# A change to a kernel

A Trainium2 kernel in raw Bass for eight cores. Each change is traced through the code before it is run; then its result is given, and at the end why.

## The inputs

From the reference program:

~~~python
D_MODEL = 1024
BATCH = 8
SEQ = 2048
DEPTH = 1
DEC_BATCH = 128
DEC_SEQ = 4
PAST_LEN = 16384
PAGE_SIZE = 128
D_MIX = D_MODEL
HEAD_DIM = 64
D_ATTN = D_MIX // 2
N_HEADS = D_ATTN // HEAD_DIM
N_KV_HEADS = 2
N_REP = N_HEADS // N_KV_HEADS
D_KV = N_KV_HEADS * HEAD_DIM
D_SSM = D_MIX - D_ATTN
SSM_GROUP = 16
N_SSM_GROUPS = D_SSM // SSM_GROUP
SSM_STATE = 64
WINDOW = 128
BLOCK = WINDOW
NUM_BUCKETS = 32
MAX_DISTANCE = 128
D_FF = 2816
D_IN = D_ATTN + 2 * D_KV + D_SSM
RMS_EPS = 1e-6
NEG_INF = -1e30
DT_MIN = 0.001
DT_MAX = 0.1
kernel_name = 'hymba_swa_sink_s5_macaron_step'
def setup_inputs(seed: int = 0) -> dict:
    key = jax.random.key(seed)
    ks = iter(jax.random.split(key, 40))
    f32 = jnp.float32
    def nrm(shape, scale):
        return jax.random.normal(next(ks), shape, f32) * scale
    w_buf = min(WINDOW, PAST_LEN)
    L, G, P, C = DEPTH, N_SSM_GROUPS, SSM_STATE, SSM_GROUP
    inp = {}
    inp['x_prompt'] = nrm((BATCH, SEQ, D_MODEL), 1.0)
    inp['x_sample'] = nrm((DEC_BATCH, DEC_SEQ, D_MODEL), 1.0)
    inp['cache_k'] = nrm((L, DEC_BATCH, w_buf, N_KV_HEADS, HEAD_DIM), 1.0)
    inp['cache_v'] = nrm((L, DEC_BATCH, w_buf, N_KV_HEADS, HEAD_DIM), 1.0)
    inp['state_ssm_re'] = nrm((L, DEC_BATCH, G, P), 0.3)
    inp['state_ssm_im'] = nrm((L, DEC_BATCH, G, P), 0.3)
    inp['rel_bias'] = nrm((NUM_BUCKETS, N_HEADS), 0.5)
    inp['ffn1_norm'] = 1.0 + nrm((L, D_MODEL), 0.01)
    inp['ffn1_w_gate'] = nrm((L, D_MODEL, D_FF), D_MODEL ** -0.5)
    inp['ffn1_w_up'] = nrm((L, D_MODEL, D_FF), D_MODEL ** -0.5)
    inp['ffn1_w_down'] = nrm((L, D_FF, D_MODEL), D_FF ** -0.5)
    inp['mix_norm'] = 1.0 + nrm((L, D_MODEL), 0.01)
    inp['w_in'] = nrm((L, D_MODEL, D_IN), D_MODEL ** -0.5)
    inp['sinks'] = nrm((L, N_HEADS), 0.5)
    inp['log_dt'] = jax.random.uniform(next(ks), (L, G), f32, math.log(DT_MIN), math.log(DT_MAX))
    inp['a_re'] = -0.5 + nrm((L, G, P), 0.01)
    inp['a_im'] = math.pi * jnp.arange(P, dtype=f32) + nrm((L, G, P), 0.01)
    inp['b_re'] = nrm((L, G, P, C), (2.0 * C) ** -0.5)
    inp['b_im'] = nrm((L, G, P, C), (2.0 * C) ** -0.5)
    inp['c_re'] = nrm((L, G, C, P), (2.0 * P) ** -0.5)
    inp['c_im'] = nrm((L, G, C, P), (2.0 * P) ** -0.5)
    inp['d_skip'] = nrm((L, D_SSM), 0.5)
    inp['w_glu'] = nrm((L, D_SSM, D_SSM), D_SSM ** -0.5)
    inp['b_glu'] = nrm((L, D_SSM), 0.01)
    inp['w_out'] = nrm((L, D_MIX, D_MODEL), D_MIX ** -0.5)
    inp['ffn2_norm'] = 1.0 + nrm((L, D_MODEL), 0.01)
    inp['ffn2_w_gate'] = nrm((L, D_MODEL, D_FF), D_MODEL ** -0.5)
    inp['ffn2_w_up'] = nrm((L, D_MODEL, D_FF), D_MODEL ** -0.5)
    inp['ffn2_w_down'] = nrm((L, D_FF, D_MODEL), D_FF ** -0.5)
    inp['final_norm'] = 1.0 + nrm((D_MODEL,), 0.01)
    return inp
~~~

## The kernel

This version passes the check below. Parts that the changes do not touch are left out, as marked.

~~~python
import contextlib
import numpy as np
import concourse.bass as bass
import concourse.mybir as mybir
from concourse.ap import AP as _AP
from concourse.bass_utils import run_bass_kernel_spmd
F32 = mybir.dt.float32
BF16 = mybir.dt.bfloat16
I32 = mybir.dt.int32
AF = mybir.ActivationFunctionType
ALU = mybir.AluOpType
NCORES = 8
D = 1024
KC = 8
DFF = 2816
NJ = 22
NJH = 11
SEQ = 2048
NS = 64
NT = SEQ + NS
TT = [(0, 512), (512, 512), (1024, 384), (1408, 384), (1792, 320)]
BLK_TILE = [0, 0, 0, 0, 1, 1, 1, 1, 2, 2, 2, 3, 3, 3, 4, 4, 4]
HALF = [[0, 1], [2, 3, 4]]
HBASE = [0, 1024]
HLEN = [1024, 1088]
HN = 256
NXB = 8
NOWN = 5
EPS = 1e-6
NEG = -30000.0
TWO_PI = 2.0 * np.pi
GELU_K = 1.0 / 0.044715
GELU_S = float(np.sqrt(2.0 / np.pi) * 0.044715)
GATE_BANK = (0, 1, 4)
UP_BANK = (2, 3, 5)
class Sig:
    def __init__(self, sem, step):
        self.sem = sem
        self.step = step
        self.n = 0
        self.at = {}
    def __call__(self, key):
        self.n += self.step
        if self.at.setdefault(key, self.n) != self.n:
            raise ValueError("two instructions signal %r" % (key,))
        return self.sem, self.step
class Signals:
    ENGINE = ('const', 'sqa', 'sqd', 'mp', 'mhi', 'mlo', 'ms', 'ln', 'rstd', 'row', 'gate', 'up', 'silu', 'prod', 'down', 'res',
# ... lines 49 to 53 left out
    def __init__(self, nc, es):
        self.nc, self.es = nc, es
        self.every = []
        self.dmas = {}
        (self.const, self.sqa, self.sqd, self.mp, self.mhi, self.mlo, self.ms, self.ln, self.rstd, self.row, self.gate, self.up, self.silu, self.prod,
         self.down, self.res, self.proj, self.uev, self.qev, self.kev, self.vproj, self.vev, self.kvo, self.score,
         self.pexp, self.pv, self.den, self.lnd, self.rden, self.attn, self.z, self.ssm, self.xz, self.y, self.gsq,
         self.gpoly, self.gtanh, self.gel, self.turned, self.sz, self.sxb, self.supd, self.sst, self.sy, self.sgsq,
         self.sgpoly, self.sgtanh, self.sgel, self.sput, self.glu, self.glut, self.gated, self.outp, self.ssc, self.ssx,
         self.ssv, self.sden, self.slnd, self.srden, self.satt, self.setd, self.seta, self.fm, self.kin, self.clear,
         self.phase, self.sine, self.warm) = [self.add(n, 1) for n in self.ENGINE]
    def add(self, name, step):
        sig = Sig(self.es.enter_context(self.nc.semaphore("s_" + name)), step)
        self.every.append(sig)
        return sig
    def dma(self, name):
        if name not in self.dmas:
            self.dmas[name] = self.add("d_" + name, 16)
        return self.dmas[name]
    def rewind(self):
        for sig in self.every:
            sig.n = 0
class Count:
    def matmul(self, *a, **k):
        return self
# ... lines 79 to 81 left out
    def __init__(self, e):
        self.e = e
        self.counting = isinstance(e, Count)
        self.upto = {}
    def wait_ge(self, sig, key):
        if self.counting:
            return
        v = sig.at[key]
        if self.upto.get(sig, 0) < v:
            self.upto[sig] = v
            self.e.wait_ge(sig.sem, v)
    def after(self, toks):
        for sig, key in toks:
            self.wait_ge(sig, key)
class Stream:
    def __init__(self, gen, rate):
        self.gen = gen
        self.rate = rate
        self.credit = 0.0
        self.done = False
# ... lines 102 to 115 left out
    def drain(self):
        while not self.done:
            self.pump(1e9)
def xb_block(pr, ydone):
    return pr >= NXB and ydone < (pr - NXB) // 4 + 1
class Mem:
    def __init__(self, nc, es):
        self.nc, self.es = nc, es
        self.dram = {}
        self.io()
        self.alloc()
    def din(self, name, shape, dt=F32):
        self.dram[name] = self.nc.dram_tensor(name, list(shape), dt, kind="ExternalInput").ap()
    def dout(self, name, shape, dt=F32):
        self.dram[name] = self.nc.dram_tensor(name, list(shape), dt, kind="ExternalOutput").ap()
    def sb(self, name, shape, dt):
        return self.es.enter_context(self.nc.sbuf_tensor(name, list(shape), dt))
    def io(self):
# ... lines 134 to 167 left out
        self.scr = self.nc.dram_tensor("scr_f", [8, 2, 256], F32).ap()
        self.bzd = self.nc.dram_tensor("scr_bz", [4, 32, 4, 4, 256], BF16).ap()
        self.ud = self.nc.dram_tensor("scr_u", [2, 4, 4, 32, 4, 272], BF16).ap()
        self.kd = self.nc.dram_tensor("scr_k", [4, 32, 4, 4, 32], BF16).ap()
        self.tabd = self.nc.dram_tensor("scr_tab", [8, 128, 2, 2, HN], F32).ap()
    def alloc(self):
# ... lines 174 to 193 left out
        self.turn = sb("turn_s", [128, 2, 16], F32)
# ... lines 195 to 199 left out
        self.ident = sb("ident_s", [128, 128], BF16)
        self.ones1 = sb("ones1_s", [128, 64], BF16)
        self.BTsc = sb("BTsc_s", [128, 2, 16, 4, 4], BF16)
# ... lines 203 to 211 left out
        self.ps = [self.es.enter_context(nc.psum_tensor("ps%d" % i, [128, 512], F32))[:] for i in range(6)]
        y = self.es.enter_context(nc.psum_tensor("psy", [128, 1024], F32))
# ... lines 214 to 218 left out
        self.pT = [self.sgt[:, 256 * i:256 * i + 256].bitcast(BF16) for i in range(4)]
# ... lines 220 to 228 left out
        self.vtok = m[:, 11904:14080].rearrange("p (b n) -> p b n", n=128)
# ... lines 230 to 232 left out
        at = self.aT[:, 5 * 1088:5 * 1088 + 6144]
# ... lines 234 to 255 left out
        self.cV = self.BzR[:].rearrange("p a b r g q -> p (a b r g q)")[:, 0:2048].rearrange("p (b n) -> p b n", n=128)
        S = self.hB[:, :].bitcast(F32)
# ... lines 258 to 261 left out
        R = self.R = self.mix[:, :].bitcast(F32)
# ... lines 263 to 293 left out
    def hs(self, kc, ti):
        hf = 0 if ti < 2 else 1
        t0, n = TT[ti]
        return self.h3[hf][:, kc, t0 - HBASE[hf]:t0 - HBASE[hf] + n]
    def as_(self, jj, ti):
        hf = 0 if ti < 2 else 1
        t0, n = TT[ti]
        return self.a3[:, jj, t0 - HBASE[hf]:t0 - HBASE[hf] + n]
    def xpart(self, ap, ti, k0, nk, o=0, n=None):
        t0, nt = TT[ti]
        n = nt if n is None else n
        return ap[:, KC * t0 + k0 * nt:KC * t0 + (k0 + nk) * nt].rearrange("p (k n) -> p k n", k=nk)[:, :, o:o + n]
    def xs(self, kc, ti, o=0, n=None):
        return self.xpart(self.xT[:, :], ti, kc, 1, o, n)[:, 0, :]
    def weight(self, buf, n):
        if buf[0] == 'ring':
            return self.wf[buf[1]][:, 0:n]
        if buf[0] == 'spare':
            return self.wm[:, 0:n]
        return self.mix[:, 1408 * buf[1]:1408 * buf[1] + n]
    def wslice(self, item):
        d = self.dram
        if item[0] == 'gu':
            return d["wgu%d" % (item[1] + 1)][item[2]].rearrange("p g k n -> p (g k n)"), 2048
        return d["wd%d" % (item[1] + 1)][item[2], item[3]].rearrange("p j n -> p (j n)"), NJH * 128
NORM_ST = (0, 2, 3, 5)
def xtok(S, st, kc, ti, o=0):
    if st == 0:
        return S.dma("x%d%d" % (ti, kc // 2 * 2 if ti == 0 else kc // 4 * 4)), 0
    return S.res, (st, kc, ti, o if st == 5 else 0)
def sqtok(S, gi, kc, ti, o=0):
    return (S.sqd if gi == 0 and ti < 2 and kc % 2 else S.sqa), (gi, kc, ti, o)
class Plan:
    def __init__(self, S, pace):
        self.S = S
        self.pace = pace
        self.steps = []
        self.bank = [[] for _ in range(8)]
# ... lines 332 to 358 left out
    def add(self, *step):
        self.steps.append(step)
    def wload(self, after=()):
        if self.nxt < len(self.items):
            m, i = self.nxt, self.ring_next % 3
            self.nxt += 1
            self.ring_next += 1
            self.add('wload', m, ('ring', i), self.items[m], list(self.ring[i]) + list(after))
            self.ready.append((('ring', i), (self.S.dma('wf%d' % i), m)))
    def wload_spare(self, after):
        m = self.nxt
        self.nxt += 1
        self.add('wload', m, ('spare',), self.items[m], list(after))
        self.ready.append((('spare',), (self.S.dma('spare'), m)))
    def wload_own(self, c):
        self.add('wload', 'own%d' % c, ('mix', c), ('d', 1, 1, c), [self.mixed_end])
        self.w_own[c] = (('mix', c), (self.S.dma('wl%d' % c), 'own%d' % c))
    def wfree(self, buf, tok):
        if buf[0] == 'spare':
            self.wm = [[tok], [tok]]
            return
        self.ring[buf[1]] = [tok]
        self.wload()
    def load_x(self, ti, k0, nk, after=()):
        self.add('x', ti, k0, nk, list(after))
        return self.S.dma("x%d%d" % (ti, k0)), 0
    def square(self, gi, kc, ti, eng='act', o=0, n=None):
        self.add('sq', gi, kc, ti, eng, o, TT[ti][1] if n is None else n, list(self.hfree[0 if ti < 2 else 1]))
    def squares_now(self, ti):
        for kc in range(KC):
            self.square(0, kc, ti, 'dve' if kc % 2 else 'act')
    def norm_now(self, gi, ti, bank):
        for _ in self.norm_fin(gi, ti, bank):
            pass
    def norm_fin(self, gi, ti, bank, o=0, n=None, split=False):
        S = self.S
# ... lines 395 to 402 left out
        self.bank[bank] = [(S.ln, (gi, ti, o))]
# ... lines 404 to 408 left out
    def norm_first_b(self):
        for ti in HALF[1]:
            for kc in range(KC):
                self.square(0, kc, ti)
                yield 0.7 * TT[ti][1] / 512.0
        for i, ti in enumerate(HALF[1]):
            yield from self.norm_fin(0, ti, 6 + i % 2)
    def final_gen(self, half):
        for i, ti in enumerate(HALF[half]):
            yield None
            yield from self.final_tile(ti, 6 + i % 2, split=True)
    def final_tile(self, ti, bank, o=0, n=None, split=False):
        n = TT[ti][1] if n is None else n
        kc = 0
        for c in self.norm_fin(3, ti, bank, o, n, split):
            if c is not None:
                kc += 1
                if kc % 2 == 0:
                    self.add('y_out', ti, o, n, kc - 2)
            yield c
    def ffn(self, f, half, pre=None, last=False):
        S = self.S
        tiles = HALF[half]
# ... lines 432 to 490 left out
    def down(self, f, half, h, c, ti, wt, b, o=0, n=None):
        n = TT[ti][1] if n is None else n
        st = 1 + h + 3 * f
        key = (st, c, ti, o)
        self.add('down', key, (f, half, h), wt, b, n, self.bank[b])
        self.bank[b] = [(self.S.res, key)]
# ... lines 497 to 517 left out
    def main(self):
        S = self.S
# ... lines 520 to 621 left out
    def setup_gen(self):
        S = self.S
# ... lines 624 to 636 left out
    def tabs_gen(self):
        S = self.S
        self.add('phase_first')
        for it in range(8):
            self.add('phase', it)
            yield None
            for i, c in enumerate((0.8, 0.8, 0.7, 0.7)):
                self.add('sine', it, i)
                yield c
        self.add('turn')
        self.hfree[1] = [(S.dma('tabo%d' % i), it) for i, it in ((0, 6), (1, 7), (2, 5))]
        self.tabs_out = list(self.hfree[1])
    def inproj(self, half):
        S = self.S
        tiles = HALF[half]
# ... lines 652 to 657 left out
        gs = []
# ... lines 659 to 670 left out
        if len(tiles) > 2:
            g = self.norm_fin(1, tiles[2], 6, split=True)
            next(g)
            gs.append(g)
# ... lines 675 to 677 left out
        def group(what, i, ti, ev):
            nonlocal cnt
            b = bk[cnt % len(bk)]
            cnt += 1
            key = (half, what, i, ti)
            self.add('proj', key, b, self.bank[b])
            self.bank[b] = [(ev, key)]
            return S.proj, key
        for i, ti in enumerate(tiles):
            if i == 1:
                bk = [4, 5, 6, 7]
# ... lines 689 to 721 left out
    def attention(self, half):
        S = self.S
        pt = [list(self.sg[0]), list(self.sg[1])]
        def scores(n, s, bk=2):
            self.add('score', half, n, s, bk, [self.bank[bk], self.bank[bk + 1]], pt[s])
            self.bank[bk] = [(S.pexp, (n, s, 0))]
            self.bank[bk + 1] = [(S.pexp, (n, s, 1))]
        def pv(n):
            self.add('pv', n, self.bank[6] + self.bank[7])
            pt[0] = pt[1] = [(S.pv, n)]
        def den(n):
            self.add('den', n, self.rt[0])
            self.bank[6] = self.bank[7] = self.rt[0] = [(S.attn, n)]
        first = 8 * half
# ... lines 736 to 738 left out
        for n in range(first + 1, first + 8):
            pv(n - 1)
            scores(n, 0)
            den(n - 1)
            yield None
            self.add('att', half, n - 1)
            scores(n, 1)
            yield None
        pv(n)
        den(n)
        self.sg = [list(pt[0]), list(pt[1])]
        yield None
        self.add('att', half, n)
    def flush_post(self):
        while self.post:
            self.step_post()
    def step_post(self):
        if self.y_queue and not (self.post or self.no_y or self.samp_live):
            self.post.append(self.y_queue.pop(0))
        for g in list(self.post):
            try:
                next(g)
            except StopIteration:
                self.post.remove(g)
    def tick(self):
        if self.slot_no != self.post_slot:
            self.post_slot = self.slot_no
            self.step_post()
    def ssm(self, half):
        S = self.S
# ... lines 769 to 782 left out
        def emit_z():
            nonlocal z_next
            pr = z_next
            z_next += 1
            self.add('z', half, pr, self.bank[4 + pr % 2])
            if pr == 15 and half == 1:
                self.add('cv_in')
        def y_gen(kt):
            yield
            self.add('y', half, kt, self.bank[6] + self.bank[7])
            for pl in range(4):
                xb[(4 * kt + pl) % NXB] = [(S.y, (half, kt, 'x'))]
            yield from self.gelu(half, kt)
# ... lines 796 to 823 left out
        for pr in range(16):
            while z_next <= pr:
                if zslots and self.slot_no > zslots[0] + 1:
                    emit_z()
                    zslots.pop(0)
# ... lines 829 to 835 left out
            for c in chain(pr):
                i += 1
                if i == 4 and pr + 2 < 16:
                    zslots.append(self.slot_no)
                if zslots and self.slot_no > zslots[0] + 1:
                    emit_z()
                    zslots.pop(0)
# ... lines 843 to 853 left out
    def ssm_end(self, half):
        return (self.S.turned, 5) if half == 0 else (self.S.ssm, (1, 15, 'l'))
    def gelu(self, half, kt):
        S = self.S
        self.add('gelu', half, kt, 0, self.rt[0] + self.rt[1])
        self.ycount += 1
        yield
        self.add('gelu', half, kt, 1, ())
        yield
        self.add('gelu', half, kt, 2, ())
        self.bank[6] = self.bank[7] = [(S.gel, (half, kt))]
        self.rt = [[(S.gel, (half, kt))], [(S.gel, (half, kt))]]
    def ssm_sample(self):
        S = self.S
        self.samp_live = True
        self.add('s_rot', list(self.hfree[1]))
        self.add('s_z', self.bank[6])
        yield
        self.add('s_add')
        self.bank[6] = [(S.supd, 0)]
# ... lines 874 to 879 left out
        self.bank[7] = [(S.sgel, 3)]
        self.rt[0] = [(S.sgel, 3)]
        self.samp_live = False
    def mix_tail(self, half):
        S = self.S
        tiles = HALF[half]
# ... lines 886 to 904 left out
        def wload(c, i):
            self.add('wo', half, c, ('wm', i), list(self.wm[i]))
            wts[c] = (('wm', i), (S.dma("wom%d" % i), (half, c)))
        wload(4, 0)
        wload(5, 1)
        def free(c):
            tok = (S.outp, (3, c, tiles[-1], 0))
            if c == 0:
                self.add('wo', half, 6, ('own', 0), [tok])
                wts[6] = (('own', 0), (S.dma("wo%d0" % half), 6))
            elif c == 4:
                self.wm[0] = [tok]
                wload(7, 0)
            elif c == 5:
                self.wm[1] = [tok]
            elif c == 7:
                self.wm[0] = [tok]
        cnt = 0
        pend = []
        for c in range(KC):
            self.dense = True
            for ti in tiles:
                b = 4 + cnt % 4
# ... lines 928 to 938 left out
        self.mixed_end = (S.outp, (3, KC - 1, tiles[-1], 0))
        self.dense = False
        yield None
        gens = []
        for i, ti in enumerate(tiles):
            if i == 2:
                yield from gens[0]
# ... lines 946 to 951 left out
    def sample_attention(self):
        S = self.S
# ... lines 954 to 963 left out
        self.bank[5] = [(S.sden, 0)]
# ... lines 965 to 967 left out
        self.bank[4] = [(S.satt, 0)]
        yield None
class Program:
    def __init__(self):
        self.nc = bass.Bass("TRN2", target_bir_lowering=False)
        self.es = contextlib.ExitStack()
        self.m = Mem(self.nc, self.es)
        self.S = Signals(self.nc, self.es)
        pace = list(self.setup_dve(Lane(Count())))
        self.S.rewind()
        self.plan = Plan(self.S, pace)
# ... lines 979 to 984 left out
            def _(e):
                self.sync(Lane(e))
            @block.gpsimd
            def _(e):
                self.gpsimd(Lane(e))
            @block.tensor
            def _(e):
                self.tensor(Lane(e))
            @block.scalar
            def _(e):
                self.scalar(Lane(e))
            @block.vector
            def _(e):
                self.vector(Lane(e))
        self.es.close()
        return self.nc
    def tensor(self, en):
        S, m, e = self.S, self.m, en.e
        ps = m.ps
        for step in self.plan.steps:
            kind, a = step[0], step[1:]
            if kind == 'mp':
# ... lines 1007 to 1009 left out
                for kc in range(KC):
                    g = 32 * (kc % 4)
                    en.wait_ge(*sqtok(S, gi, kc, ti, o))
                    mm = e.matmul(ps[bank][g:g + 32, :n], m.ones[:, 0:32], m.hs(kc, ti)[:, o:o + n], start=kc < 4, stop=kc >= 4,
                                  skip_group_check=True)
                mm.then_inc(*S.mp((gi, ti, o)))
            elif kind == 'ms' and a[-1]:
                gi, ti, bank, o, n, rb, _, _, _ = a
                hl = m.rt[rb].bitcast(BF16)
                en.wait_ge(S.mhi, (gi, ti, o))
                en.wait_ge(S.mlo, (gi, ti, o))
                e.matmul(ps[bank][:, :n], m.ones[:], hl[:, 0:n], start=True, stop=False)
                e.matmul(ps[bank][:, :n], m.ones[:], hl[:, 512:512 + n], start=False, stop=True).then_inc(*S.ms((gi, ti, o)))
            elif kind == 'ms':
                gi, ti, bank, o, n, rb, had, _, _ = a
# ... lines 1025 to 1080 left out
            elif kind == 'score':
# ... lines 1082 to 1089 left out
                for c, g in corners:
                    gs = slice(64 * g, 64 * g + 64)
                    if s == 0:
                        b0, nb = (2 * c, 2) if n else (1, 1)
                    else:
                        b0, nb = 2 - c, 1
                    o = 256 if s == 0 and n == 0 else 0
                    e.matmul(ps[bk + g][64 * c:64 * c + 64, o:o + 256 * nb], m.ident[gs, 64 - 64 * g:128 - 64 * g], m.bias[gs, b0:b0 + nb],
                             start=True, stop=False, skip_group_check=True)
                for r in range(4):
                    en.wait_ge(S.qev, (half, 'q', r, ti))
                for kb in (n - 1, n) if n else (0,):
                    en.wait_ge(S.kev, (half if kb >= 8 * half else 0, 'k', 0, BLK_TILE[kb]))
                def scored(c, g, key, h, o):
                    gs = slice(64 * g, 64 * g + 64)
                    return e.matmul(ps[bk + g][64 * c:64 * c + 64, o:o + 256], m.kT[gs, key:key + 64], m.q[gs, :, q0 + 64 * h:q0 + 64 * h + 64],
                                    start=False, stop=True, skip_group_check=True)
                if s == 0:
                    if n:
                        for c, g in corners:
                            scored(c, g, 128 * (n - 1) + 64 * c, 0, 0)
                    for c, g in corners:
                        mm = scored(c, g, 128 * (n - 1) + 64 if c else 128 * n, c, 256)
                        if c == corners[-1][0]:
                            mm.then_inc(*S.score((n, s, g)))
                else:
                    for c, g in corners:
                        mm = scored(c, g, 128 * n + 64 * c, 1, 0)
                        if c == 1:
                            mm.then_inc(*S.score((n, s, g)))
            elif kind == 'pv':
                n, had = a
                en.after(had)
                en.wait_ge(S.setd, 'ones1')
                for s in range(2):
                    for g in range(2):
                        en.wait_ge(S.pexp, (n, s, g))
                for kb in (n - 1, n) if n else (0,):
                    en.wait_ge(S.vev, kb)
                for h in range(2) if n else (1,):
                    for den in range(2):
                        for g in range(2):
                            gs = slice(64 * g, 64 * g + 64)
                            mm = e.matmul(ps[6 + h][gs, 256 * den:256 * den + 256], m.ones1[:, :] if den else m.vtok[:, n - 1 + h, gs],
                                          m.pT[2 * h + g][:, 0:256], start=den == 0, stop=n == 0, skip_group_check=True)
                for den in range(2):
                    for h in range(2) if n else (0,):
                        hs = slice(64 * h, 64 * h + 64)
                        for g in range(2):
                            gs = slice(64 * g, 64 * g + 64)
                            mm = e.matmul(ps[6 + h][gs, 256 * den:256 * den + 256], m.ones1[hs, :] if den else m.vtok[hs, n - h, gs],
                                          m.pT[g][hs, 256:512], start=n == 0 and den == 0, stop=True, skip_group_check=True)
                mm.then_inc(*S.pv(n))
            elif kind == 'z':
                half, pr, had = a
                kt, pl = pr // 4, pr % 4
                en.wait_ge(S.dma('bzi'), (3, 3))
                en.wait_ge(S.dma('ux%d' % kt), (half, 3))
                en.after(had)
                for r in range(2):
                    mm = e.matmul(ps[4 + pr % 2][:, HN * r:HN * r + HN], m.BzU[:, kt, pl, r, :], m.ux[kt][:, pl, :],
                                  start=r == 0, stop=True, skip_group_check=True)
                mm.then_inc(*S.z((half, pr)))
            elif kind == 'y':
                half, kt, had = a
                en.wait_ge(S.dma('kin'), (3, 3))
                en.wait_ge(S.dma('ux%d' % kt), (half, 3))
                en.wait_ge(S.ssm, (half, 4 * kt + 3, 'l'))
                en.after(had)
                for l in range(4):
                    for r in range(2):
                        for pl in range(4):
                            pr = 4 * kt + pl
                            mm = e.matmul(m.psY[32 * pl:32 * pl + 32, l, :], m.CpR[:, pr, l, r, :], m.Xb[half][pr % NXB][:, r, 0:HN],
                                          start=l % 2 == 0 and r == 0, stop=False, skip_group_check=True)
                mm.then_inc(*S.y((half, kt, 'x')))
                for l in range(4):
                    for pl in range(4):
                        mm = e.matmul(m.psY[32 * pl:32 * pl + 32, l, :], m.Kin[:, kt, pl, l, :], m.ux[kt][:, pl, :],
                                      start=False, stop=True, skip_group_check=True)
                mm.then_inc(*S.y((half, kt, 'y')))
            elif kind == 's_z':
                had, = a
                en.wait_ge(S.dma('bzi'), (3, 3))
                en.wait_ge(S.dma('uxs'), (3, 3))
                en.after(had)
                for kt in range(4):
                    for pl in range(4):
                        for r in range(2):
                            o = 128 * kt + 32 * pl + 16 * r
                            mm = e.matmul(ps[6][:, o:o + 16], m.BzU[:, kt, pl, r, :], m.uxs[:, kt, pl, :],
                                          start=o == 0, stop=True, skip_group_check=True)
                mm.then_inc(*S.sz(0))
            elif kind == 's_y':
                kt, had, _ = a
                ys = ps[7][:, 0:256].rearrange("p (k l b) -> p k l b", k=4, l=4)
                en.wait_ge(S.dma('kin'), (3, 3))
                en.wait_ge(S.dma('uxs'), (3, 3))
                en.wait_ge(S.sxb, 0)
                en.after(had)
                for l in range(4):
                    for r in range(2):
                        for pl in range(4):
                            e.matmul(ys[32 * pl:32 * pl + 32, kt, l, :], m.CpR[:, 4 * kt + pl, l, r, :], m.XbS[:, 4 * kt + pl, r, :],
                                     start=kt == 0 and l == 0 and r == 0, stop=False, skip_group_check=True)
                for l in range(4):
                    for pl in range(4):
                        mm = e.matmul(ys[32 * pl:32 * pl + 32, kt, l, :], m.Kin[:, kt, pl, l, :], m.uxs[:, kt, pl, :],
                                      start=False, stop=True, skip_group_check=True)
                if kt == 3:
                    mm.then_inc(*S.sy(0))
            elif kind == 's_sc':
                had, _ = a
                en.wait_ge(S.dma('ckt'), 0)
                for r in range(4):
                    en.wait_ge(S.qev, (1, 'q', r, 4))
                for g in range(2):
                    gs = slice(64 * g, 64 * g + 64)
                    en.after(had[g])
                    e.matmul(ps[4 + g][:, 0:256], m.ident[:], m.BTsc[:, g].rearrange("p b r t -> p (b r t)"), start=True, stop=False)
                    for b in range(16):
                        mm = e.matmul(ps[4 + g][:, 16 * b:16 * b + 16], m.cKT[gs, b, :], m.q[gs, :, 1024 + 4 * b:1028 + 4 * b],
                                      start=False, stop=b == 15)
                    mm.then_inc(*S.ssc(('c', g)))
            elif kind == 's_sn':
                had, _ = a
                for g in range(2):
                    gs = slice(64 * g, 64 * g + 64)
                    en.after(had[g])
                    e.matmul(ps[6 + g][0:64, 0:256], m.ident[gs, 64 - 64 * g:128 - 64 * g], m.BTsn[gs, :, :], start=True, stop=False)
                    en.wait_ge(S.kev, (1, 'k', 0, 4))
                    e.matmul(ps[6 + g][0:64, 0:256], m.kT[gs, SEQ:SEQ + 64], m.q[gs, :, 1024:1088],
                             start=False, stop=True).then_inc(*S.ssc(('n', g)))
            elif kind == 's_pv':
                o_had, d_had, _ = a
                en.after(o_had)
                en.after(d_had)
                en.wait_ge(S.vev, 16)
                en.wait_ge(S.dma('cv'), 0)
                en.wait_ge(S.ssx, ('n', 1))
                for g in range(2):
                    gs = slice(64 * g, 64 * g + 64)
                    e.matmul(ps[4][gs, 0:256], m.vtok[0:64, 16, gs], m.pT[2 + g][0:64, 0:256], start=True, stop=False)
                    for b in range(16):
                        e.matmul(ps[4][gs, 16 * b:16 * b + 16], m.cV[:, b, gs], m.pT[g][:, 16 * b:16 * b + 16], start=False, stop=b == 15)
                    e.matmul(ps[5][gs, 0:256], m.ones1[0:64, :], m.pT[2 + g][0:64, 0:256], start=True, stop=False)
                    mm = e.matmul(ps[5][gs, 0:256], m.ones1[:, :], m.pT[g][:, 0:256], start=False, stop=True)
                mm.then_inc(*S.ssv(0))
            elif kind == 'glu':
                half, ti, had, _ = a
                l0, n = TT[ti][0] - HBASE[half], TT[ti][1]
                en.wait_ge(S.dma('wglu%d' % half), 0)
                en.wait_ge(S.gel, (half, 3))
                if half == 1:
                    en.wait_ge(S.sput, 3)
                for oc in range(4):
                    en.after(had[oc])
                    for kt in range(4):
                        mm = e.matmul(ps[4 + oc][:, :n], m.wglu[:, kt, oc * 128:(oc + 1) * 128], m.yS[kt][:, l0:l0 + n], start=kt == 0, stop=kt == 3)
                    mm.then_inc(*S.glu((half, ti, oc)))
            elif kind == 'outp':
                key, half, (buf, t_w), b, had = a
                _, c, ti, _ = key
                l0, n = TT[ti][0] - HBASE[half], TT[ti][1]
                w = m.wo_own[half][buf[1]] if buf[0] == 'own' else m.wm[:, 1024 * buf[1]:1024 * buf[1] + 1024]
                w3 = w.rearrange("p (k n) -> p k n", k=8)
                en.wait_ge(*t_w)
                en.after(had)
                for blk in range(17):
                    if BLK_TILE[blk] == ti and blk < 16:
                        en.wait_ge(S.attn, blk)
                    elif BLK_TILE[blk] == ti:
                        en.wait_ge(S.satt, 0)
                for i in range(8):
                    if i == 4:
                        en.wait_ge(S.gated, (half, ti, 3))
                    rhs = m.q[:, i, l0:l0 + n] if i < 4 else m.yS[i - 4][:, l0:l0 + n]
                    mm = e.matmul(ps[b][:, :n], w3[:, i, :], rhs, start=i == 0, stop=i == 7)
                mm.then_inc(*S.outp(key))
            elif kind == 'setup':
                label, had = a
                if label == 'bias_pe':
                    en.wait_ge(S.dma('ssm_in'), 15)
                    en.after(had)
                    e.matmul(ps[7][0:8, 0:256], m.rb_s[0:32, 0:8], m.oh_s[0:32, :], start=True, stop=True).then_inc(*S.fm(0))
                elif label in ('kin_pe0', 'kin_pe1', 'kin_pe2', 'kin_pe3'):
                    kt = int(label[-1])
# ... lines 1277 to 1285 left out
    def scalar(self, en):
        S, m, e = self.S, self.m, en.e
        ps = m.ps
        for step in self.plan.steps:
# ... lines 1290 to 1293 left out
            elif kind == 'sq':
                gi, kc, ti, eng, o, n, had = a
                if eng != 'act':
                    continue
                en.wait_ge(*xtok(S, NORM_ST[gi], kc, ti, o))
                en.after(had)
# ... lines 1300 to 1340 left out
            elif kind == 'score':
                half, n, s, bk, _, p_had = a
                ks, c0, c1 = slice(0, 128 if n or s else 64), 0 if n or s else 256, 256 if s else 512
                for g in range(2):
                    en.wait_ge(S.score, (n, s, g))
                    en.after(p_had)
                    e.activation(out=m.pT[2 * s + g][ks, c0:c1], in_=ps[bk + g][ks, c0:c1], func=AF.Exp).then_inc(*S.pexp((n, s, g)))
            elif kind == 'den':
                n, _ = a
                en.wait_ge(S.den, n)
                e.activation(out=m.rt[0], in_=m.rt[0], func=AF.Ln).then_inc(*S.lnd(n))
                en.wait_ge(S.lnd, n)
# ... lines 1353 to 1362 left out
            elif kind == 's_y':
                kt, _, rt_had = a
                if kt < 3:
                    continue
                en.wait_ge(S.sy, 0)
                en.after(rt_had)
# ... lines 1369 to 1373 left out
            elif kind == 's_sc':
                _, sg_had = a
                for g in range(2):
                    en.wait_ge(S.ssc, ('c', g))
                    en.after(sg_had)
                    e.activation(out=m.pT[g][:, 0:256], in_=ps[4 + g][:, 0:256], func=AF.Exp).then_inc(*S.ssx(('c', g)))
            elif kind == 's_sn':
                _, sg_had = a
                for g in range(2):
                    en.wait_ge(S.ssc, ('n', g))
                    en.after(sg_had)
                    e.activation(out=m.pT[2 + g][0:64, 0:256].rearrange("p (b r t) -> p r b t", b=16, r=4),
                                 in_=ps[6 + g][0:64, 0:256].rearrange("p (r b t) -> p r b t", r=4, b=16), func=AF.Exp).then_inc(*S.ssx(('n', g)))
            elif kind == 's_pv':
# ... lines 1388 to 1400 left out
            elif kind == 'setup':
                label, _ = a
                if label in ('p_dt', 'c_dt'):
                    L = m.LP if label == 'p_dt' else m.LC
# ... lines 1405 to 1409 left out
                elif label in ('p_mag', 'c_mag'):
                    L = m.LP if label == 'p_mag' else m.LC
# ... lines 1412 to 1415 left out
                elif label in ('p_s1', 'c_s1'):
                    L = m.LP if label == 'p_s1' else m.LC
                    en.wait_ge(S.setd, label[0] + '_fr')
                    e.activation(out=L['s1'], in_=L['xi'], func=AF.Sin, scale=TWO_PI).then_inc(*S.seta(label))
                elif label in ('p_sh', 'c_sh'):
                    L = m.LP if label == 'p_sh' else m.LC
# ... lines 1422 to 1424 left out
            elif kind == 'sine':
# ... lines 1426 to 1437 left out
                else:
                    en.wait_ge(S.sine, (it, 'q'))
                    e.activation(out=out[:, :, 0, :], in_=out[:, :, 0, :], func=AF.Copy, scale=-2.0, bias=1.0).then_inc(*S.sine((it, 'c')))
            elif kind == 'turn':
                tb = m.turn
                en.wait_ge(S.phase, 'turn')
                e.activation(out=tb[:, 1, :], in_=m.p16, func=AF.Sin, scale=m.sgc[:, 0:1]).then_inc(*S.sine(('t', 's')))
                e.activation(out=tb[:, 0, :], in_=m.p16, func=AF.Sin, scale=m.sgc[:, 1:2]).then_inc(*S.sine(('t', 'h')))
# ... lines 1446 to 1449 left out
    def vector(self, en):
        S, m, e = self.S, self.m, en.e
        ps = m.ps
        mul, add, sub = ALU.mult, ALU.add, ALU.subtract
        setup = self.setup_dve(en)
        for step in self.plan.steps:
# ... lines 1456 to 1461 left out
            elif kind == 'sq':
                gi, kc, ti, eng, o, n, had = a
                if eng != 'dve':
                    continue
                x = m.xs(kc, ti, o, n)
                en.wait_ge(*xtok(S, NORM_ST[gi], kc, ti, o))
# ... lines 1468 to 1511 left out
            elif kind == 'vproj':
# ... lines 1513 to 1515 left out
                en.wait_ge(S.dma('kino'), 0)
                e.tensor_copy(out=m.vtok[0:n, blk, :], in_=ps[b][0:n, 128:256]).then_inc(*S.vev(blk))
            elif kind == 'den':
                n, rt_had = a
                rt = m.rt[0].rearrange("p (h r q) -> p h r q", h=2, r=4)
                en.wait_ge(S.pv, n)
                en.wait_ge(S.setd, 'es')
                en.after(rt_had)
                e.tensor_tensor(out=rt, in0=m.att[:, :, 1], in1=m.ES[:].unsqueeze(1).unsqueeze(3).to_broadcast([128, 2, 4, 64]), op=add).then_inc(*S.den(n))
            elif kind == 'att':
                half, n = a
# ... lines 1527 to 1535 left out
            elif kind == 'chain':
# ... lines 1537 to 1539 left out
                C = m.tab[half][b][:, 0, :].unsqueeze(1).to_broadcast([128, 2, HN])
                T = m.tab[half][b][:, 1, :].unsqueeze(1).to_broadcast([128, 2, HN])
                P, Q, W = m.Pb[half], m.Qb[half], m.Tb[half]
# ... lines 1543 to 1582 left out
            elif kind == 'turned':
                wr, wi = m.stW[:, :, 0], m.stW[:, :, 1]
                tc, ts = m.turn[:, 0, :], m.turn[:, 1, :]
                q0, q1 = m.Tb[0][:, 0, 0:16], m.Tb[0][:, 0, 16:32]
                en.wait_ge(S.sine, ('t', 'c'))
                en.wait_ge(S.ssm, (0, 15, 'l'))
                for r, (c, s, op) in enumerate(((tc, ts, sub), (ts, tc, add))):
                    if r:
                        en.wait_ge(S.turned, 2)
# ... lines 1592 to 1596 left out
            elif kind == 'gelu':
# ... lines 1598 to 1601 left out
                elif i == 2:
                    p = lambda ap: ap.rearrange("p l n -> p n l")
                    en.wait_ge(S.gtanh, (half, kt))
                    if half == 1 and kt == 0:
                        en.wait_ge(S.dma('kvo'), 33)
                    e.scalar_tensor_tensor(out=m.yS[kt][:, 0:1024].rearrange("p (n l) -> p n l", l=4), in0=p(m.G), scalar=1.0, in1=p(m.psY),
# ... lines 1608 to 1667 left out
    def setup_dve(self, en):
        S, m, e = self.S, self.m, en.e
        mul, add, sub = ALU.mult, ALU.add, ALU.subtract
        at = [0]
        def done(ins, key=None):
            at[0] = at[0] + 1 if key is None else at[0]
            last[0] = (S.setd, at[0] if key is None else key)
            ins.then_inc(*S.setd(last[0][1]))
        last = [(S.dma('ssm_in'), 15)]
        def chained():
            en.wait_ge(*last[0])
        def tt(o, x, y, op, key=None):
            chained()
            done(e.tensor_tensor(out=o, in0=x, in1=y, op=op), key)
        def ts(o, x, s1, s2, op0, op1=None, key=None):
            chained()
            if op1 is None:
                done(e.tensor_scalar(out=o, in0=x, scalar1=s1, scalar2=None, op0=op0), key)
            else:
                done(e.tensor_scalar(out=o, in0=x, scalar1=s1, scalar2=s2, op0=op0, op1=op1), key)
        def stt(o, x, s, y, op0, op1, key=None):
            chained()
            done(e.scalar_tensor_tensor(out=o, in0=x, scalar=s, in1=y, op0=op0, op1=op1), key)
        def cp(o, x, key=None):
            chained()
            done(e.tensor_copy(out=o, in_=x), key)
        def fill(o, v, key=None):
            chained()
            done(e.memset(o, v), key)
# ... lines 1697 to 1903 left out
    def gpsimd(self, en):
        S, m, e = self.S, self.m, en.e
        d = m.dram
        for step in self.plan.steps:
            kind, a = step[0], step[1:]
            if kind == 'wload':
# ... lines 1910 to 1912 left out
                en.after(had)
                e.dma_start(out=m.weight(buf, n), in_=src).then_inc(*sig(key))
            elif kind == 'win':
                half, what, had = a
# ... lines 1917 to 1925 left out
            elif kind == 'wo':
# ... lines 1927 to 1929 left out
                if where == 'own':
                    e.dma_start(out=m.wo_own[half][i], in_=src).then_inc(*S.dma("wo%d%d" % (half, i))(c))
                else:
                    e.dma_start(out=m.wm[:, 1024 * i:1024 * i + 1024], in_=src).then_inc(*S.dma("wom%d" % i)((half, c)))
            elif kind == 'ckt_in':
                en.wait_ge(S.score, (15, 1, 1))
                e.dma_start(out=m.cKT, in_=d["cKT"]).then_inc(*S.dma('ckt')(0))
            elif kind == 'cv_in':
                en.wait_ge(S.z, (1, 15))
                e.dma_start(out=m.cV, in_=d["cV"]).then_inc(*S.dma('cv')(0))
            elif kind == 'setup_in':
                e.dma_start(out=m.ident[:], in_=d["cst_ident"]).then_inc(*S.dma('id')(0))
                e.memset(m.CpR[:], 0.0).then_inc(*S.clear('cpr'))
                e.memset(m.Kin[:], 0.0).then_inc(*S.clear('kin'))
# ... lines 1944 to 1948 left out
            elif kind == 'phase_first':
# ... lines 1950 to 1952 left out
                en.wait_ge(S.setd, 'phi')
                e.tensor_tensor(out=m.p16, in0=m.j16, in1=m.phi2[:], op=ALU.mult).then_inc(*S.phase('turn'))
            elif kind == 'phase':
                it, = a
# ... lines 1957 to 1962 left out
    def sync(self, en):
        S, m, e = self.S, self.m, en.e
        d = m.dram
        outs = []
        for step in self.plan.steps:
# ... lines 1968 to 1976 left out
            elif kind == 'setup_in':
# ... lines 1978 to 1983 left out
                for i, (dst, src) in enumerate(loads):
                    e.dma_start(out=dst, in_=src).then_inc(*S.dma('ssm_in')(i))
            elif kind == 'setup':
                if a[0] == 'blm_clear':
# ... lines 1988 to 2048 left out
            elif kind == 'kv_out':
# ... lines 2050 to 2054 left out
                for b in range(16):
                    e.dma_start(out=d["ks"][b, 124:128, :], in_=kv[4 * b:4 * b + 4, 256:384]).then_inc(*S.dma('kvo')(2 + 2 * b))
                    e.dma_start(out=d["vs"][b, 124:128, :], in_=kv[4 * b:4 * b + 4, 384:512]).then_inc(*S.dma('kvo')(3 + 2 * b))
                outs.append((S.dma('kvo'), 33))
# ... lines 2059 to 2066 left out
            elif kind == 'copy':
# ... lines 2068 to 2070 left out
                en.after(had)
                e.dma_start(out=dst[bs, 0:124, :], in_=src[bs, 4:128, :]).then_inc(*S.dma('cp')(i))
                if i == 7:
                    outs.append((S.dma('cp'), 7))
# ... lines 2075 to 2082 left out
def _build():
    return Program().build()
def _layout(inputs):
# ... lines 2086 to 2136 left out
    shared["cst_eye"] = np.ascontiguousarray(np.tile(np.eye(32, dtype=f32), (4, 1)))
# ... lines 2138 to 2141 left out
    for c in range(NCORES):
        X = np.concatenate([xp[c], xs[16 * c:16 * c + 16].reshape(NS, D)], 0)
# ... lines 2144 to 2155 left out
_NC_CACHE = {}
def _get_nc():
    if 'nc' not in _NC_CACHE:
        _NC_CACHE['nc'] = _build()
    return _NC_CACHE['nc']
def kernel(**inputs):
# ... lines 2162 to 2169 left out
    ks = np.zeros((1, 128, 128, 2, 64), np.float32); vs = np.zeros_like(ks)
    rs = np.zeros((1, 128, 32, 64), np.float32); is_ = np.zeros_like(rs)
    for c in range(NCORES):
        o = outs[c]
        yT = np.asarray(o["yT"])
        Y = np.concatenate([yT[:, KC * t0:KC * (t0 + n)].reshape(128, KC, n).transpose(1, 0, 2).reshape(D, n).T for t0, n in TT], 0)
# ... lines 2176 to 2187 left out
~~~

## The check

Each version is built for the chip and then run in the instruction-level simulator with its race detector on. The run must end, and the outputs must be finite and agree with the reference within bounds. A version can fail by a data race, a semaphore race, a deadlock, NaN or inf, wrong values, a read of memory that it has not written, or a refusal by the build. The simulator fills memory that was never written with NaN and refuses most reads of bytes that still belong to an earlier tile.

## Change 1, to the kernel above

~~~diff
--- before.py
+++ after.py
@@ -1126,12 +1126,18 @@
                         en.wait_ge(S.pexp, (n, s, g))
                 for kb in (n - 1, n) if n else (0,):
                     en.wait_ge(S.vev, kb)
-                for h in range(2) if n else (1,):
-                    for den in range(2):
-                        for g in range(2):
-                            gs = slice(64 * g, 64 * g + 64)
-                            mm = e.matmul(ps[6 + h][gs, 256 * den:256 * den + 256], m.ones1[:, :] if den else m.vtok[:, n - 1 + h, gs],
-                                          m.pT[2 * h + g][:, 0:256], start=den == 0, stop=n == 0, skip_group_check=True)
+                for den in range(2):
+                    for turn in range(2):
+                        for k in range(2):
+                            h = (k + turn) % 2
+                            if n == 0 and h == 0:
+                                continue
+                            ks = slice(64 * k, 64 * k + 64)
+                            for g in range(2):
+                                gs = slice(64 * g, 64 * g + 64)
+                                mm = e.matmul(ps[6 + h][gs, 256 * den:256 * den + 256], m.ones1[ks, :] if den else m.vtok[ks, n - 1 + h, gs],
+                                              m.pT[2 * h + g][ks, 0:256], start=den == 0 and turn == 0, stop=n == 0 and turn == 1,
+                                              skip_group_check=True)
                 for den in range(2):
                     for h in range(2) if n else (0,):
                         hs = slice(64 * h, 64 * h + 64)
@@ -1204,13 +1210,16 @@
                 for r in range(4):
                     en.wait_ge(S.qev, (1, 'q', r, 4))
                 for g in range(2):
-                    gs = slice(64 * g, 64 * g + 64)
                     en.after(had[g])
-                    e.matmul(ps[4 + g][:, 0:256], m.ident[:], m.BTsc[:, g].rearrange("p b r t -> p (b r t)"), start=True, stop=False)
-                    for b in range(16):
+                    e.matmul(ps[4 + g][:, 0:256], m.ident[:], m.BTsc[:, g].rearrange("p b r t -> p (b r t)"), start=True, stop=False,
+                             skip_group_check=True)
+                for b in range(16):
+                    for g in range(2):
+                        gs = slice(64 * g, 64 * g + 64)
                         mm = e.matmul(ps[4 + g][:, 16 * b:16 * b + 16], m.cKT[gs, b, :], m.q[gs, :, 1024 + 4 * b:1028 + 4 * b],
-                                      start=False, stop=b == 15)
-                    mm.then_inc(*S.ssc(('c', g)))
+                                      start=False, stop=b == 15, skip_group_check=True)
+                        if b == 15:
+                            mm.then_inc(*S.ssc(('c', g)))
             elif kind == 's_sn':
                 had, _ = a
                 for g in range(2):
@@ -1227,13 +1236,17 @@
                 en.wait_ge(S.vev, 16)
                 en.wait_ge(S.dma('cv'), 0)
                 en.wait_ge(S.ssx, ('n', 1))
-                for g in range(2):
-                    gs = slice(64 * g, 64 * g + 64)
-                    e.matmul(ps[4][gs, 0:256], m.vtok[0:64, 16, gs], m.pT[2 + g][0:64, 0:256], start=True, stop=False)
-                    for b in range(16):
-                        e.matmul(ps[4][gs, 16 * b:16 * b + 16], m.cV[:, b, gs], m.pT[g][:, 16 * b:16 * b + 16], start=False, stop=b == 15)
-                    e.matmul(ps[5][gs, 0:256], m.ones1[0:64, :], m.pT[2 + g][0:64, 0:256], start=True, stop=False)
-                    mm = e.matmul(ps[5][gs, 0:256], m.ones1[:, :], m.pT[g][:, 0:256], start=False, stop=True)
+                halves = [slice(64 * g, 64 * g + 64) for g in range(2)]
+                for b, src in ((4, m.vtok[0:64, 16, :]), (5, None)):
+                    for g, gs in enumerate(halves):
+                        e.matmul(ps[b][gs, 0:256], m.ones1[0:64, :] if src is None else src[:, gs], m.pT[2 + g][0:64, 0:256],
+                                 start=True, stop=False, skip_group_check=True)
+                for g, gs in enumerate(halves):
+                    e.matmul(ps[5][gs, 0:256], m.ones1[:, :], m.pT[g][:, 0:256], start=False, stop=True, skip_group_check=True)
+                for b in range(16):
+                    for g, gs in enumerate(halves):
+                        mm = e.matmul(ps[4][gs, 16 * b:16 * b + 16], m.cV[:, b, gs], m.pT[g][:, 16 * b:16 * b + 16], start=False, stop=b == 15,
+                                      skip_group_check=True)
                 mm.then_inc(*S.ssv(0))
             elif kind == 'glu':
                 half, ti, had, _ = a
~~~

### Trace

1. The hunks, in order.
 - Hunk 1, `pv`: the 128-row products into `ps[6 + h]` become pairs of 64-row products over `ks`, ordered by `den`, `turn`, `k`, `g`, with `h = (k + turn) % 2`. It touches PSUM 6 and 7, `ones1`, `vtok`, `pT` and the start/stop flags. The second loop and `S.pv(n)` are unchanged.
 - Hunk 2, `s_sc`: both identity products come first, then `b` is outer and `g` inner. It touches PSUM 4 and 5 and `S.ssc(('c', g))`.
 - Hunk 3, `s_pv`: the opening products of PSUM 4 and 5 come first, then the `ones1` closers, then the `cV` products with `g` inside. `S.ssv(0)` moves to a PSUM 4 product.

2. Hunk 1, operands. Are all the sliced bytes written?
 - The stationary operand is `ones1[ks, :]` or `vtok[ks, n - 1 + h, gs]`, 64 rows by 64 columns. The moving operand is `pT[2 * h + g][ks, 0:256]`, on the same rows. Start partitions 0 and 64 are legal, and the output's 64 partitions start at 0 or 64.
 - At n=0 only h=1 remains, which reads `pT[2]` and `pT[3]`. ScalarE writes them with `ks` 0:128 and columns 0:256 for s=1. `vtok` block 0 is awaited through `S.vev`.
 - At n=5, h=0 reads `pT[0]` and `pT[1]`, columns 0:256, all 128 rows; h=1 reads `pT[2]` and `pT[3]`. All four `pexp` keys are awaited, and `S.setd, 'ones1'` covers the ones.
 - n=15 has the same form, with blocks 14 and 15 awaited. No unwritten bytes here.

3. Hunk 1, flags in queue order. Does a start clear another sum?
 - For n>0 and den=0, turn 0 gives (k0, h0) with start to bank 6 for g=0 and g=1, then (k1, h1) with start to bank 7. Each g owns two quadrants, so g=1's start leaves g=0's bits alone.
 - Turn 1 gives (k0, h1) and (k1, h0) without start, so both add to columns 0:256.
 - For den=1 no start is given. Columns 256:512 had their bits cleared by the den=0 start, so the first product overwrites and the second adds.
 - At n=0, turn 0 reaches only k=1 (start) and turn 1 only k=0 (stop). Bank 6 gets its start in the second loop at `n == 0 and den == 0`.
 - Taken in order, the sums are the same as before.

4. Hunk 1, PE placement. Can two of these products write one bank at the same time?
 - The new order for n>0, den=0 is:
   a. rows 0–63 → bank 6, partitions 0–63
   b. rows 0–63 → bank 6, partitions 64–127
   c. rows 64–127 → bank 7, partitions 0–63
   d. rows 64–127 → bank 7, partitions 64–127
   e. rows 0–63 → bank 7, partitions 0–63
   f. rows 0–63 → bank 7, partitions 64–127
   g. rows 64–127 → bank 6, partitions 0–63
   h. rows 64–127 → bank 6, partitions 64–127
 - c and e write the same bank, quadrants and columns 0:256 from different row tiles. So do d and f. Only d stands between c and e, and no wait is issued.
 - The Trainium skill's PSUM page says that different row tiles may not access one PSUM bank at the same time, that software must synchronise them, and that such writes into one bank and quadrant raise the collision error at four or more columns. Here there are 256.
 - Does queue order close it? The TensorE page states that MATMULs start and end in program order, but also that tiles on distinct row groups run concurrently, with starts a few ns apart. Ordered starts do not separate c from e.
 - Does any line separate them? The only waits are at the head of the step, and `mm.then_inc(*S.pv(n))` comes after the last product. Not closed.

5. Other trips through the same place.
 - n=0, den=0: rows 64–127 → bank 7 for g=0 and g=1, then rows 0–63 → bank 7 for g=0 and g=1. It is the same pair of row tiles on one bank, in the very first `pv`.
 - Turn 1 of den=0 into turn 0 of den=1: h, on rows 64–127, writes bank 6, and the next product is rows 0–63 into bank 6.
 - End of the first loop into the second, n>0: the last product is rows 64–127 into bank 6; the second loop opens with rows 0–63, `ps[6]`. The same pair again.
 - n=15 repeats this. The pairing recurs in all 16 blocks.

6. Did the old order have such a pair? The old first loop used all 128 rows, so it occupied both row halves. The second loop fixes rows `hs` = h to bank 6 + h: rows 0–63 only bank 6, rows 64–127 only bank 7. In `score`, rows `gs` go to `ps[bk + g]`, again one row half per bank. The crossing of row half and bank is new with `turn`.

7. Hunk 2. Does interleaving g mix row tiles in a bank?
 - g=0 uses `cKT[0:64]` and bank 4; g=1 uses rows 64–127 and bank 5. b=0, b=7 and b=15 keep that map.
 - The identity product spans all rows and opens each bank once, so `start=False` products add on its bits.
 - `had[0]` and `had[1]` are both awaited before any write. The signals come at b=15, g=0 and then g=1, the order in which ScalarE waits for them.
 - When ScalarE reads bank 4 after the first signal, PE has only bank 5 left in this step. Closed.

8. Hunk 3. Is a row tile crossed, or a signal early?
 - The openers are 64-row products on rows 0–63 for both banks and both g. The closers and `cV` products use all 128 rows. No product runs on rows 64–127 alone, so the row-tile pair of step 4 does not arise.
 - Each start covers the quadrants of its own g, and the g=1 start leaves the g=0 bits.
 - b=0 writes columns 0:16 and b=15 columns 240:256, each for g=0 and g=1, added to the opener.
 - `S.ssv(0)` is on the last bank 4 product. By the TensorE page matmuls end in program order, so the bank 5 products are finished too.
 - `S.ssx ('n', 1)` is the fourth and last increment of that signal, so all four `pT` tiles are ready. Closed.

9. Deadlock and semaphores. No wait is removed, and each key is still signalled once: `S.pv(n)`, `S.ssc(('c', 0))`, `S.ssc(('c', 1))`, `S.ssv(0)`. Counts are unchanged. Nothing here can hang or be met by another increment.

10. Weighing. The sums are right in queue order, all operands are written before use, and hunks 2 and 3 close. What stays open is `pv`: consecutive products from different 64-row tiles into one PSUM bank and the same quadrants, with nothing between them, from the first block on. It is a bank conflict inside one engine. The remaining doubt is whether the check models concurrent row tiles; if it took TensorE as strictly serial, the version would pass. The forecast is a PSUM conflict in `pv`.

Verdict before the run: it fails with a data race (chance of passing: 36 in 100).

### Result

The version failed with a data race.

~~~text
PsumBankConflict: PSUM bank conflict (core 0): PE WRITE(psy) and the earlier PE WRITE(psy) both use PSUM bank 7, partitions 0-31, and nothing orders them: the earlier instruction is PE instruction #2082 and engine PE is only synchronized with PE instructions through #2068. PSUM collision: two Tensor Engine matmuls from different row tiles (stationary operands at SBUF partitions 64 and 0, tiling mode 64x64) write the same PSUM bank quadrant (partitions 0-63 and 0-63) without ordering. The PE array runs different row tiles of one tiling mode concurrently; on trn2 this is NRT error 1004 (PSUM_COLLISION) at 4 or more fp32 columns per matmul and silently wrong sums at 1-2 columns.
Prior Instruction I-3263 :  PE Matmult out=[dt.float32@psy_set+512:[[1024, 64], [1, 256]]] in=[dt.bfloat16@sg_s_set+132096:[[2048, 64], [1, 256]], dt.bfloat16@mix_s_set+913024:[[14080, 64], [1, 64]]] start_tensor_calc=True stop_tensor_calc=False tile_size=(64, 64) tile_position=(64, 0) 
Current Instruction I-3265 :  PE Matmult out=[dt.float32@psy_set+512:[[1024, 64], [1, 256]]] in=[dt.bfloat16@sg_s_set+1024:[[2048, 64], [1, 256]], dt.bfloat16@mix_s_set+11904:[[14080, 64], [1, 64]]] start_tensor_calc=False stop_tensor_calc=True tile_size=(64, 64) tile_position=(0, 0) 
~~~

## Trying a fix

Steps 4 and 5 found this in `pv`. I-3263 is rows 64–127 (`k` = 1) and I-3265 rows 0–63 (`k` = 0) at n=0, both into bank 7. With the split products kept, a repair needs a completed-product wait or an explicit drain wherever a bank changes row half; one suffices if all crossed pairings precede all straight ones.

~~~diff
--- before.py
+++ after.py
@@ -1127,8 +1127,8 @@
                 for kb in (n - 1, n) if n else (0,):
                     en.wait_ge(S.vev, kb)
-                for den in range(2):
-                    for turn in range(2):
+                for turn in range(2):
+                    for den in range(2):
                         for k in range(2):
-                            h = (k + turn) % 2
+                            h = (k + turn + 1) % 2
                             if n == 0 and h == 0:
                                 continue
@@ -1139,4 +1139,7 @@
                                               m.pT[2 * h + g][ks, 0:256], start=den == 0 and turn == 0, stop=n == 0 and turn == 1,
                                               skip_group_check=True)
+                    if turn == 0:
+                        mm.then_inc(*S.pv((n, 'turn')))
+                        en.wait_ge(S.pv, (n, 'turn'))
                 for den in range(2):
                     for h in range(2) if n else (0,):
~~~

Turn 0 sends row half k to bank 7 - k, then PE waits for its last product. Turn 1 and the second loop both send row half k to bank 6 + k, so no further crossing remains. The `den` = 0 starts still open every sum. `S.pv` gains one count per block, and waits by key pick up the new totals. The risk is a left-out use of `S.pv` that assumes one count per block, which is unlikely. Chance of passing: 90 in 100.

The patched version passed the check.

The run confirms that the swapped loops and one wait per block remove the race; the patched version was not run on a chip. It cures the fault by ordering the only point inside `pv` where a bank changes row half. It gives up overlap between turn 0 and turn 1, and the immediate rotation for each `den`. The `s_sc` and `s_pv` hunks passed with it. No other printed place needs the wait.

## Why change 1 failed

The deciding rule comes from the message and the Trainium skill's PSUM page: different row tiles of one tiling mode may not write one bank quadrant unordered, and PE issue order does not supply that order. Before the change, full-height products and a fixed pairing of row half with bank protected these lines. A chip would be harmed too: the same page reports error 1004 at four or more columns, and each product here has 256.

The trace in hindsight. Steps 4 and 5 decided it; step 5's n=0 trip is the reported pair. The failing run stopped there, so it did not show the crossing at n>0.

Step 7 is false where it says "`had[0]` and `had[1]` are both awaited before any write". The loop runs `en.after(had[g])` and then that bank's identity product, so bank 4 is written before `had[1]` is awaited. Each bank's own list still precedes its writes, so the closing stands.

Step 8's "fourth and last increment" likely holds, but it rests on `s_sc` preceding `s_sn` in the left-out lines of `sample_attention`.

Step 10 is false where it calls the clashing products consecutive "with nothing between them". Products that share a quadrant have at least one other product between them, as d stands between c and e in step 4 and I-3264 between the reported pair. What is missing between them is an ordering.

The first result settles step 10's doubt: the check does model concurrent row tiles. The patched version keeps the `s_sc` and `s_pv` reorderings, so the simulator accepts them together with the mended `pv`.

To carry over. When a full-height matmul is split into 64-row halves whose order rotates over PSUM banks, list row half against bank and quadrant for successive products. Two row tiles of one tiling mode that meet in one bank quadrant need an ordering between them, such as a wait for the earlier product's completion, since PE program order is not enough.
